# A change to a kernel

A Trainium2 kernel in Tile. Each change is traced through the code before it is run; then its result is given, and at the end why.

## The inputs

From the reference program:

~~~python
D_MODEL = 1024
BATCH = 1
SEQ = 1024
DEPTH = 1
HEAD_DIM = 64
A_Q_HEADS = 8
A_KV_HEADS = 2
B_HEADS = 8
D_MIX = (A_Q_HEADS + B_HEADS) * HEAD_DIM
A_Q_W = A_Q_HEADS * HEAD_DIM
A_KV_W = A_KV_HEADS * HEAD_DIM
B_W = B_HEADS * HEAD_DIM
D_IN = A_Q_W + 2 * A_KV_W + 3 * B_W
WINDOW = 128
BLOCK = 128
ROT_DIMS = HEAD_DIM // 4
ROPE_THETA = 500000.0
GRID_W = 64
NA_ROWS_MAX = 8
NA_COLS = 16
N_EXPERTS = 32
TOP_K = 4
D_FF = 1024
SWIGLU_LIMIT = 7.0
SWIGLU_ALPHA = 1.702
MOE_BLOCK = 128
EPS = 1e-5
NEG = -1e30
kernel_name = "hybrid_swa_natten_moe_adaln"
_first_inputs = setup_inputs
_narrow_inputs = setup_inputs
_drawn_inputs = setup_inputs
def setup_inputs(seed: int = 0) -> dict:
    key = jax.random.key(seed)
    ks = jax.random.split(key, 20)
    f32 = jnp.float32
    nrm = lambda k, shape, sc: jax.random.normal(k, shape, f32) * sc
    return {
        "x": nrm(ks[0], (BATCH, SEQ, D_MODEL), 1.0),
        "c": nrm(ks[1], (BATCH, D_MODEL), 1.0),
        "w_ada": nrm(ks[2], (DEPTH, D_MODEL, 6 * D_MODEL), D_MODEL ** -0.5),
        "b_ada": nrm(ks[3], (DEPTH, 6 * D_MODEL), 0.02),
        "w_in": nrm(ks[4], (DEPTH, D_MODEL, D_IN), D_MODEL ** -0.5),
        "sink": nrm(ks[5], (DEPTH, A_Q_HEADS), 1.0),
        "rpb": nrm(ks[6], (DEPTH, B_HEADS, 2 * NA_ROWS_MAX - 1, 2 * NA_COLS - 1), 0.5),
        "g_out_a": 1.0 + nrm(ks[7], (DEPTH, A_Q_W), 0.02),
        "g_out_b": 1.0 + nrm(ks[8], (DEPTH, B_W), 0.02),
        "w_out": nrm(ks[9], (DEPTH, D_MIX, D_MODEL), D_MIX ** -0.5),
        "w_router": nrm(ks[10], (DEPTH, D_MODEL, N_EXPERTS), D_MODEL ** -0.5),
        "b_router": nrm(ks[11], (DEPTH, N_EXPERTS), 0.01),
        "w_gate_up": nrm(ks[12], (DEPTH, N_EXPERTS, D_MODEL, 2 * D_FF), D_MODEL ** -0.5),
        "b_gate_up": nrm(ks[13], (DEPTH, N_EXPERTS, 2 * D_FF), 0.01),
        "w_down": nrm(ks[14], (DEPTH, N_EXPERTS, D_FF, D_MODEL), D_FF ** -0.5),
        "b_down": nrm(ks[15], (DEPTH, N_EXPERTS, D_MODEL), 0.01),
        "g_final": 1.0 + nrm(ks[16], (D_MODEL,), 0.02),
    }
def setup_inputs(seed=0):
    import zlib
    import numpy as np
    out = dict(_first_inputs(seed))
    spreads = {}
    factors = {}
    for name, (base, spread) in spreads.items():
        noise = np.random.default_rng([zlib.crc32(name.encode()), seed]).standard_normal(out[name].shape)
        drawn = base * np.exp(spread * noise) if base else spread * noise
        out[name] = __import__('jax').numpy.asarray(drawn.astype(out[name].dtype))
    for name, factor in factors.items():
        out[name] = (out[name] * factor).astype(out[name].dtype)
    return out
def setup_inputs(seed=0):
    out = dict(_narrow_inputs(seed))
    wider = {'sink': 6.69,
     'g_out_a': 3.14,
     'g_out_b': 3.15,
     'b_gate_up': 12.0,
     'b_down': 12.0,
     'g_final': 3.26}
    for name, times in wider.items():
        mean = out[name].mean()
        out[name] = (mean + times * (out[name] - mean)).astype(out[name].dtype)
    return out
def setup_inputs(seed=0):
    import zlib
    import numpy as np
    out = dict(_drawn_inputs(seed))
    spreads = {}
    factors = {}
    for name, (base, spread) in spreads.items():
        noise = np.random.default_rng([zlib.crc32(name.encode()), seed]).standard_normal(out[name].shape)
        drawn = base * np.exp(spread * noise) if base else spread * noise
        out[name] = __import__('jax').numpy.asarray(drawn.astype(out[name].dtype))
    for name, factor in factors.items():
        out[name] = (out[name] * factor).astype(out[name].dtype)
    return out
~~~

## The kernel

This version passes the check below. Parts that the changes do not touch are left out, as marked.

~~~python
import numpy as np
import concourse.bass as bass
from concourse import mybir
F32 = mybir.dt.float32
F32R = mybir.dt.float32r
I32 = mybir.dt.int32
U32 = mybir.dt.uint32
AF = mybir.ActivationFunctionType
ALU = mybir.AluOpType
AX = mybir.AxisListType
PSUM = bass.MemoryType.PSUM
DRAM = bass.MemoryType.DRAM
D = 1024
S = 1024
NT = 8
KD = 8
E = 32
FF = 1024
EPS = 1e-5
NEG = -1e30
LIM = 7.0
ALPHA = 1.702
PITCH = 1152
ROWS = PITCH + S
MAXITEMS = 64
STEPS = 25
# ... lines 27 to 33 stand in the diff
STEPS_AHEAD = [2, 2, 2, 2, 1, 1, 1, 1]
BEGUN = sum(STEPS_AHEAD)
LOOK = 5
SLOTS = ["ep", "wp", "lp", "lp"] + ["wp"] * 6
def visits():
    v = []
    for r, cap in enumerate(PLAN):
        off = 0
        while off < cap:
            end = min(cap, off + 512) if r or off else AHEAD
            blocks = []
            while off < end:
                n = min(128, end - off)
                blocks.append((off, n))
                off += n
            v.append(("H" if len(blocks) > 1 else "L", r, blocks))
    return v
def plain(v):
    return v[2][-1][1] <= 32 and len(v[2]) == 1
def span(v):
# ... lines 54 to 60 stand in the diff
    if kind == "g" and span(v):
        return 12 * KP * max(span(v), 256) / 2400
    return sum(block_cost(v, b[1]) for b in v[2]) + 0.12 * len(v[2])
def merged(vis):
    cost = lambda p: pe_cost(vis[p[0]], p[1])
    streams = []
    for st in "HL":
        q = []
        for n, v in enumerate(vis):
            if v[0] == st:
                q += [(n, "g", f, kh) for f in range(4) for kh in range(NP)]
                if st == "H":
                    q += [(n, "d", c, kh) for c in range(2) for kh in range(NP)]
                else:
                    q += [(n, "d", c, kh) for hh in range(2) for c in range(2)
                          for kh in range(NP // 2 * hh, NP // 2 * (hh + 1))]
        streams.append(q)
    hq, lq = streams
    out, hq = hq[:ALONE], hq[ALONE:]
    moved = lambda p: 1.45 + (0.3 * len(vis[p[0]][2]) if p[1] == "d" else 0)
    rate = sum(moved(p) for p in hq + lq) / sum(cost(p) for p in hq + lq)
    i, j, ahead = 0, 0, 0.0
    while i < len(hq) or j < len(lq):
        heavy = j >= len(lq) or (i < len(hq) and ahead >= 0)
        p = hq[i] if heavy else lq[j]
        i, j = i + heavy, j + (not heavy)
        out.append(p)
        ahead += moved(p) - cost(p) * rate
    return out
def places(seq, vis):
    M = len(seq)
    whole = lambda m: plain(vis[seq[m][0]])
    loads = {}
    for m in range(M):
        n, kind, c, kh = seq[m]
        loads.setdefault((n, kind, c, kh // 2), []).append(m)
    cooks = [(3 * (m - LOOK), 3 * m + 1, m) for m in range(M) if not whole(m)]
    spans = []
    for pair in loads.values():
        end = 3 * pair[1] + 1 if whole(pair[1]) else 3 * (pair[1] - LOOK)
        last = 3 * pair[1] if whole(pair[1]) else 3 * (pair[0] - LOOK)
        spans.append((pair[0], end, last))
    spans.sort()
    base = 3 * LOOK + 9
    used = [0] * (3 * M + 2 * base)
    room = lambda t: len(SLOTS) - 2 * (t < 3 * BEGUN - 1)
    for a, b, m in cooks:
        for t in range(a, b + 1):
            used[t + base] += 1
    first = [-10 ** 6] * 2
    jobs, s = [], -LOOK
    for m, end, last in spans:
        while True:
            a = 3 * s - 1
            if m < ALONE:
                ok = first[0] <= a
            else:
                ok = s >= BEGUN and all(used[t + base] < room(t) for t in range(a, end + 1))
            if ok:
                break
            s += 1
            assert 3 * s - 1 < last, (m, s)
        if m < ALONE:
            first = sorted([first[1], end + 1])
        for t in range(a, end + 1):
            used[t + base] += 1
        jobs.append((a, end, "load", m))
    jobs += [(a, b, "cook", m) for a, b, m in cooks]
    jobs.sort()
    free = [-10 ** 6 + i for i in range(len(SLOTS))]
    at, slot = {}, {}
    for a, end, what, m in jobs:
        if what == "load" and m < ALONE:
            able = [0, 1]
        elif a < 3 * BEGUN - 1:
            able = [i for i in range(len(SLOTS)) if SLOTS[i] != "lp" and i > 1]
        else:
            able = range(len(SLOTS))
        i = min((i for i in able if free[i] < a), key=lambda i: free[i])
        free[i] = end
        if what == "load":
            at.setdefault((a + 1) // 3, []).append((m, i))
# ... lines 143 to 145 left out
def constants():
# ... lines 147 to 169 left out
    caps = np.array(PLAN, np.float32)
# ... lines 171 to 175 left out
class Kernel:
# ... lines 177 to 182 left out
    def mm3(self, ps, lh, ll, rh, rl, start, stop):
        mm = self.nc.tensor.matmul
        mm(ps, lh, rh, start=start, stop=False)
        mm(ps, ll, rh, start=False, stop=False)
        mm(ps, lh, rl, start=False, stop=stop)
    def split(self, hi, lo, src, eng_lo=None):
        nc = self.nc
        nc.scalar.activation(hi, src, AF.Copy)
        (eng_lo or nc.vector).tensor_tensor(lo, src, hi.bitcast(F32), op=ALU.subtract)
    def run(self):
        tc, nc = self.tc, self.nc
        with tc.tile_pool(name="dr", bufs=1, space=DRAM) as dr, tc.tile_pool(name="cp", bufs=1) as cp:
# ... lines 195 to 220 left out
            self.oh = op.tile([128, KD, S], F32R, name="oh")
            self.ol = op.tile([128, KD, S], F32R, name="ol")
# ... lines 223 to 233 left out
    def proj_and_a(self):
        tc, nc = self.tc, self.nc
        V, A, P, T = nc.vector, nc.scalar, nc.gpsimd, nc.tensor
# ... lines 237 to 240 left out
        ):
            self.ps = ps
            hh = hp.tile([128, KD, S], F32R, name="hh")
            hl = hp.tile([128, KD, S], F32R, name="hl")
# ... lines 245 to 263 left out
            def keys_values(i):
# ... lines 265 to 272 left out
                kts.append(kt)
                if i:
                    k_turn(i - 1)
            with tc.tile_pool(name="xp", bufs=1) as xp, tc.manual_schedule(engines={mybir.EngineType.SP}):
# ... lines 277 to 281 left out
                for z in "0,1,w0,w1,2,w2,3,w3,4,w4,5,w5,w6,w7,6,7".split(","):
                    if z[0] == "w":
                        n = int(z[1:])
                        c, kk = divmod(n, 2)
                        w = wts[n] = xp.tile([128, 4, 512], F32, name="wa", bufs=2)
                        nc.sync.dma_start(w, self.w_ada[0, kk * 512:(kk + 1) * 512, c * 512:(c + 1) * 512]
# ... lines 288 to 301 left out
                xT = xp.tile([128, KD, S], F32, name="xT")
# ... lines 303 to 317 left out
                for c in range(4):
                    acc = xp.tile([128, 512], F32, name="acc", bufs=2)
                    for k in range(KD):
# ... lines 321 to 333 left out
                for t0, t1 in ((0, 128), (128, 256), (256, 512), (512, 768), (768, 1024)):
                    for k in range(KD):
# ... lines 336 to 339 left out
                        (P if k % 3 == 2 else V).tensor_tensor(hl[:, k, sl], x, hh[:, k, sl].bitcast(F32),
# ... lines 341 to 344 left out
            with tc.tile_pool(name="pp", bufs=1, reuse_waits="tile") as pp:
# ... lines 346 to 356 left out
                def proj(u):
                    g, i = units[u]
                    if i == 0 and g == 1:
                        wq.append(self.w_chunk(256))
# ... lines 361 to 380 left out
    def fillers(self, ccol):
        nc, pp, ps = self.nc, self.pp, self.ps
        A = nc.scalar
# ... lines 384 to 386 left out
        for n in range(2):
            ws.append(self.w_chunk(1792 + 256 if n == 0 else 768))
# ... lines 389 to 398 left out
        for m, (d, c0, sc) in enumerate(todo):
            if m + 1 < len(todo):
                ws.append(self.w_chunk(todo[m + 1][1]))
            wh, wl = ws[-2] if m + 1 < len(todo) else ws[-1]
            for f in range(2):
                for t in range(2):
                    p = ps.tile([128, 512], F32, name="pm", bufs=3)
                    fs, ts = slice(f * 128, f * 128 + 128), slice(t * 512, t * 512 + 512)
                    for k in range(KD):
# ... lines 408 to 426 left out
    def halves(self, p, sc=1.0):
        n = p.shape[1]
        hi, lo = [self.pp.tile([128, 512], F32R, name="sth", tag="st", bufs=2)[:, :n] for _ in range(2)]
        self.nc.scalar.activation(hi, p, AF.Copy, scale=sc)
        self.nc.vector.scalar_tensor_tensor(lo, p, sc, hi.bitcast(F32), op0=ALU.mult, op1=ALU.subtract)
        return hi.bitcast(F32), lo.bitcast(F32)
    def w_chunk(self, c0):
# ... lines 434 to 436 left out
        lo = pool.tile([128, KD, 256], F32R, name="wlo", bufs=bufs)
        hi = pool.tile([128, KD, 256], F32R, name="whi", bufs=bufs)
        for kk in range(2):
            ks = slice(4 * kk, 4 * kk + 4)
            raw = self.kp.tile([128, 4, 256], F32, name="wraw", bufs=2)
            self.loaded = nc.sync.dma_start(raw, self.w_in[0, kk * 512:(kk + 1) * 512, c0:c0 + 256]
                                            .rearrange("(k p) n -> p k n", p=128)).ins
            self.split(hi[:, ks, :], lo[:, ks, :], raw, nc.gpsimd if kk else nc.vector)
        return hi, lo
    def t_form(self, p, i, wh, wl, cs):
        sl = slice(i * 128, (i + 1) * 128)
        for k in range(KD):
            self.mm3(p, self.hh[:, k, sl], self.hl[:, k, sl], wh[:, k, cs], wl[:, k, cs], k == 0, k == KD - 1)
    def rope_op(self, t, i):
        P = self.nc.gpsimd
# ... lines 452 to 455 left out
        P.tensor_tensor(a, t[:, :, 0:16], rp[:, None, 0:16].to_broadcast([128, n, 16]), op=ALU.mult)
        P.tensor_tensor(b[:, :, 0:8], t[:, :, 8:16], rp[:, None, 16:24].to_broadcast([128, n, 8]), op=ALU.mult)
        P.tensor_tensor(b[:, :, 8:16], t[:, :, 0:8], rp[:, None, 24:32].to_broadcast([128, n, 8]), op=ALU.mult)
        P.tensor_tensor(t[:, :, 0:16], a, b, op=ALU.add)
# ... lines 460 to 480 left out
    def scores_a(self, unit, q):
        g, i = unit
        nc, pp, ps = self.nc, self.pp, self.ps
        V, A, T = nc.vector, nc.scalar, nc.tensor
# ... lines 485 to 510 left out
    def out_a(self, unit, s):
        g, i = unit
        nc, pp, ps = self.nc, self.pp, self.ps
        A, T = nc.scalar, nc.tensor
# ... lines 515 to 539 left out
    def ada_rest(self, ccol):
        nc, pp, ps = self.nc, self.pp, self.ps
        V = nc.vector
        for n in range(8):
            c0 = 2048 + 512 * n
            acc = pp.tile([128, 512], F32, name="aacc", bufs=1)
            for k in range(KD):
# ... lines 547 to 586 left out
    def clear(self):
# ... lines 588 to 590 left out
        for m, d in enumerate((self.d_h2, *self.d_y)):
            for r in range(0, PITCH, 128):
# ... lines 593 to 595 left out
                if m:
                    self.added[m - 1].append(w)
# ... lines 598 to 604 left out
    def squares(self, q, o, pool, first, eng=None):
        P = eng or self.nc.gpsimd
        if first:
            P.tensor_tensor(q, o, o, op=ALU.mult)
        else:
            t = pool.tile([128, 128], F32, name="osq", bufs=1)
            P.tensor_tensor(t, o, o, op=ALU.mult)
            P.tensor_tensor(q, q, t, op=ALU.add)
# ... lines 613 to 617 left out
    def ahead(self):
# ... lines 619 to 621 left out
        self.wor = [self.w_out_rows(k) for k in range(KD)]
    def w_out_rows(self, k):
        t = self.ap.tile([128, D], F32, name="wor", bufs=KD)
        self.nc.sync.dma_start(t, self.w_out[0, k * 128:(k + 1) * 128, :])
        return t
    def attention_b(self, op):
        tc, nc = self.tc, self.nc
        V, A, P, T = nc.vector, nc.scalar, nc.gpsimd, nc.tensor
# ... lines 630 to 632 left out
        ):
# ... lines 634 to 636 left out
            def keys(h):
                kh = bp.tile([128, S], F32R, name="kBh")
                kl = bp.tile([128, S], F32R, name="kBl")
                for t, d in zip((kh, kl), self.d_k):
                    for u in range(2):
                        P.dma_start(t[64 * u:64 * u + 64], d[h * 64:(h + 1) * 64, :])
                q = bp.tile([128, S], F32R, name="qB")
                P.dma_start(q, self.d_q[h * 128:(h + 1) * 128, :])
# ... lines 645 to 685 left out
            def outs(u):
# ... lines 687 to 696 left out
                if h % 2:
# ... lines 698 to 700 left out
                    if i % 4 == 3:
                        due.append((u + 2, h // 2, i - 3))
# ... lines 703 to 721 left out
    def scores_b(self, h, i, hd, s):
        nc, bp, pb = self.nc, self.bp, self.pb
        V, A, T = nc.vector, nc.scalar, nc.tensor
# ... lines 725 to 777 left out
    def out_proj(self):
        tc, nc = self.tc, self.nc
        V, A, P, T = nc.vector, nc.scalar, nc.gpsimd, nc.tensor
        idt, ones = self.idt, self.ones
        wp = tc.alloc_tile_pool(name="wo", bufs=1, reuse_waits="tile")
        wo = []
        for k in range(KD):
            raw = self.wor[k]
            hi = wp.tile([128, D], F32R, name=f"woh{k}")
            lo = wp.tile([128, D], F32R, name=f"wol{k}")
            self.split(hi, lo, raw, P if k % 3 == 2 else V)
            wo.append((hi, lo))
# ... lines 790 to 794 left out
        ):
# ... lines 796 to 803 left out
            wr = qp.tile([128, KD, 32], F32, name="wr")
# ... lines 805 to 860 left out
    def half(self, x, m):
        nc, pq, bc, wo, i = self.nc, self.pq, self.bc, self.wo, x["i"]
        V, A, P = nc.vector, nc.scalar, nc.gpsimd
# ... lines 864 to 873 left out
        (V if m else P).tensor_tensor(ya, ya, bc["gate_m"][:, cs], op=ALU.mult)
        (V if m else P).tensor_tensor(xt, xt, ya, op=ALU.add)
        A.activation(ya, xt, AF.Square, accum_out=x["ss"][:, m:m + 1])
    def mix_on(self, x, **_):
        nc, bc, i = self.nc, self.bc, x["i"]
        V, A = nc.vector, nc.scalar
# ... lines 880 to 892 left out
    def turn_h(self, x, **_):
        nc, ya = self.nc, x["ya"]
        x["ht"] = self.qp.tile([128, KD, 128], F32, name="ht", bufs=1)
# ... lines 896 to 901 left out
    def logits(self, x, wr, br, **_):
        nc = self.nc
        pr = x["pr"] = self.pq.tile([128, 512], F32, name="pr", bufs=3)
        for k in range(KD):
# ... lines 906 to 908 left out
    def top(self, x, ie, **_):
        nc, qp, pr, i = self.nc, self.qp, x["pr"], x["i"]
        V, A, P, T = nc.vector, nc.scalar, nc.gpsimd, nc.tensor
# ... lines 912 to 932 left out
    def places(self, x, macc, gd, lo32, ie, ip, **_):
        nc, qp, pr, w, oh, mk, i = self.nc, self.qp, x["pr"], x["w"], x["oh"], x["mk"], x["i"]
        V, P, T = nc.vector, nc.gpsimd, nc.tensor
# ... lines 936 to 947 left out
        for j in range(4):
            s = P.indirect_dma_start(out=self.d_l, out_offset=bass.IndirectOffsetOnAxis(ap=pi[:, j:j + 1], axis=0),
# ... lines 950 to 952 left out
            self.scat.append(s)
# ... lines 954 to 963 left out
    def first_y(self, x, bd, **_):
        nc, i = self.nc, x["i"]
        for m in range(2):
# ... lines 967 to 979 left out
            self.added[m].append(s)
    def lead(self, macc, ie, oh, e):
        nc, ep = self.nc, self.ep
        V, T, P = nc.vector, nc.tensor, nc.gpsimd
# ... lines 984 to 1003 left out
        for j in range(AHEAD // 128):
            t = ep.tile([128, 2], I32, name="ls", bufs=AHEAD // 128)
            nc.sync.dma_start(t, lv[bass.ds(reg, 1), 128 * j:128 * j + 128, :].rearrange("a s t -> (a s) t"))
            ls.append(t)
        for j in range(AHEAD // 128):
            t = ep.tile([128, D], F32, name="xg", bufs=2)
            P.indirect_dma_start(out=t, out_offset=None, in_=self.d_h2[0:PITCH + 128 * LEAD],
                                 in_offset=bass.IndirectOffsetOnAxis(ap=ls[j][:, 0:1], axis=0))
            xg.append(t)
# ... lines 1013 to 1030 left out
    def rank(self, qp, pq, macc, ie, ip, cap, oh, e):
        nc = self.nc
        V, A, P, T = nc.vector, nc.scalar, nc.gpsimd, nc.tensor
# ... lines 1034 to 1078 left out
        it = qp.tile([128, 2], F32, name="itf")
# ... lines 1080 to 1086 left out
    def experts(self):
        tc, nc = self.tc, self.nc
        V, A, P, T = nc.vector, nc.scalar, nc.gpsimd, nc.tensor
        vis = visits()
        seq = merged(vis)
        M = len(seq)
        nxt, prev = {}, {}
        for st in "HL":
            mine = [n for n, v in enumerate(vis) if v[0] == st]
# ... lines 1096 to 1104 left out
        wp = tc.alloc_tile_pool(name="wp", bufs=1, reuse_waits="tile")
# ... lines 1106 to 1109 left out
        loads_at, slot_of = places(seq, vis)
        def reg(n):
            if vis[n][1] == 0:
                return led["reg"]
            if n not in regs:
                r = vis[n][1]
# ... lines 1116 to 1120 left out
        def load(m, i):
# ... lines 1122 to 1127 left out
            for q in range(2):
                raw[n, kind, c, kh + q] = t if plain(vis[n]) else t[:, KP * q:KP * (q + 1), :]
        def cook(m):
            if plain(vis[seq[m][0]]):
                return
            w = raw.pop(seq[m])
            t = slot(slot_of[m], [128, 2, KP, 512], F32R)
            hi, lo = t[:, 0], t[:, 1]
            A.activation(hi, w, AF.Copy)
            for eng, cs in ((V, slice(0, 352)), (P, slice(352, 512))):
                eng.tensor_tensor(lo[:, :, cs], w[:, :, cs], hi[:, :, cs].bitcast(F32), op=ALU.subtract)
            cooked[m] = (hi, lo)
        def get_lists(n):
            st, r, blocks = vis[n]
            e = reg(n)
            ls = []
            for off, nt in blocks:
                t = wp.tile([128, 2], I32, name="ls" + st, bufs=12 if st == "H" else 8)
                for p0 in groups(vis[n], nt):
                    nc.sync.dma_start(t[p0:p0 + nt], lv[bass.ds(e, 1), off:off + nt, :].rearrange("a s t -> (a s) t"))
                ls.append(t)
            lists[n] = ls
        def get_bias(n):
            st = vis[n][0]
            if span(vis[n]):
                bt = led["bt"] if n == 0 else self.bias_rows(reg(n))
                pt = scratch(n == 0)
                T.transpose(pt[:, 0:16], bt, self.idt[:16, :16])
                bias = wp.tile([128, 16], F32, name="biasC", bufs=2)
                V.tensor_copy(bias[:, 0:8], pt[:, 0:8])
                V.tensor_scalar(bias[:, 8:16], pt[:, 8:16], 1.0, None, op0=ALU.add)
                biases[n] = bias
                return
            bias = lp.tile([128, 2048], F32, name="bias" + st)
            nc.sync.dma_start(bias[0:1, :], self.b_gate_up[0][bass.ds(reg(n), 1), :])
            P.partition_broadcast(bias, bias[0:1, :])
            biases[n] = bias
        def get_rows(n, j):
            st, r, blocks = vis[n]
            off, nt = blocks[j]
            ls = lists[n][j]
            xg = self.ep.tile([128, D], F32, name="xg", bufs=2)
            P.indirect_dma_start(out=xg[:nt], out_offset=None, in_=self.d_h2,
                                 in_offset=bass.IndirectOffsetOnAxis(ap=ls[:nt, 0:1], axis=0))
            blk.setdefault(n, []).append(dict(n=n, j=j, nt=nt, ls=ls, xg=xg))
        def scratch(early=False):
            if early:
                return ph.tile([128, 512], F32, name="accH", bufs=4)
            return pw.tile([128, 512], F32, name="pt", bufs=2)
        def turn(src, dst, nt, k0, early=False):
            n = src.shape[1] // 128
            hi, lo = dst
            step = 512 // nt
            for m in range(0, n, step):
                c = min(step, n - m)
                pt = scratch(early)
                for k in range(c):
                    T.transpose(pt[:, k * nt:(k + 1) * nt], src[:, (m + k) * 128:(m + k + 1) * 128],
                                self.idt[:nt, :nt])
                pt = pt[:, :c * nt].rearrange("p (k t) -> p k t", k=c)
                if lo is None:
                    V.tensor_copy(hi[:, k0 + m:k0 + m + c, :], pt)
                else:
                    self.split(hi[:, k0 + m:k0 + m + c, :], lo[:, k0 + m:k0 + m + c, :], pt)
        def parts(name, n):
            st, r, blocks = vis[n]
            if st == "H":
                t = wp.tile([128, 2 * KD * WIDE], F32R, name=name + st)
            else:
                t = lp.tile([128, 2048], F32R, name=name + st)
            sp = span(vis[n])
            out, at = [], 0
            if plain(vis[n]):
                w = t.bitcast(F32)[:, 0:KD * 32].rearrange("p (k t) -> p k t", k=KD)
                return w, [(w, w, None)]
            if sp and name == "x":
                w = t[:, 0:2 * KD * sp].rearrange("p (u k t) -> p u k t", u=2, k=KD)
                return w, [(None, w[:, 0, :, o - blocks[0][0]:o - blocks[0][0] + nt],
                            w[:, 1, :, o - blocks[0][0]:o - blocks[0][0] + nt]) for o, nt in blocks]
            full = sum(b[1] for b in blocks if b[1] > 64)
            w = t[:, 0:2 * KD * full].rearrange("p (u k t) -> p u k t", u=2, k=KD) if full else None
            for o, nt in blocks:
                if nt > 64:
# ... lines 1211 to 1218 stand in the diff
            if j == 0:
                xs[n] = parts("x", n)
            turn(b["xg"][:b["nt"]], xs[n][1][j][1:], b["nt"], 0, n == 0)
        def glu_w(n, f, j, pg, pu):
            sp = span(vis[n])
            if f == j == 0:
                hs[n] = parts("h", n)
            kk = 2 * f + j
            bc = biases[n]
            g = wp.tile([128, 512], F32, name="t", bufs=3)[:, :sp]
            a = wp.tile([128, 512], F32, name="sg", bufs=2)[:, :sp]
            u = wp.tile([128, 512], F32, name="t", bufs=3)[:, :sp]
            V.tensor_scalar(g, pg[:, :sp], bc[:, kk:kk + 1], LIM, op0=ALU.add, op1=ALU.min)
            A.activation(a, g, AF.Sigmoid, scale=ALPHA)
            V.tensor_scalar(u, pu[:, :sp], bc[:, 8 + kk:9 + kk], LIM + 1.0, op0=ALU.add, op1=ALU.min)
            V.tensor_tensor(a, a, g, op=ALU.mult)
            V.scalar_tensor_tensor(a, u, 1.0 - LIM, a, op0=ALU.max, op1=ALU.mult)
            w, blocks = hs[n]
            full = w.shape[3]
            self.split(w[:, 0, kk, :full], w[:, 1, kk, :full], a[:, :full])
            if full < sp:
                _, hi, lo = blocks[-1]
                self.split(hi[:, kk, :], lo[:, kk, :], a[:, full:])
        def glu(b, p, f):
            nt = b["nt"]
            if len(late) == 4:
                settle(*late[0][1:3])
            t = wp.tile([128, 512], F32, name="t", bufs=3)[:nt]
            a = wp.tile([128, 256], F32, name="a", bufs=4)[:nt]
            bv = biases[b["n"]].rearrange("p (u n) -> p u n", u=2)[:, :, 256 * f:256 * f + 256]
            t2 = t.rearrange("p (u n) -> p u n", u=2)
            *more, o = groups(vis[b["n"]], nt)
            V.tensor_tensor(t2, p[o:o + nt].rearrange("p (u n) -> p u n", u=2), bv[o:o + nt], op=ALU.add)
            for o in more:
                V.tensor_tensor(t, p[o:o + nt], t, op=ALU.add)
            V.tensor_scalar(t[:, 0:256], t[:, 0:256], LIM, None, op0=ALU.min)
            V.tensor_scalar(t[:, 256:512], t[:, 256:512], LIM, -LIM, op0=ALU.min, op1=ALU.max)
            A.activation(a, t[:, 0:256], AF.Sigmoid, scale=ALPHA)
            V.tensor_tensor(a, a, t[:, 0:256], op=ALU.mult)
            V.scalar_tensor_tensor(a, t[:, 256:512], 1.0, a, op0=ALU.add, op1=ALU.mult)
            if f == b["j"] == 0:
                hs[b["n"]] = parts("h", b["n"])
            late.append((self.pe_time + 8.0, b, f, a))
        def settle(b=None, f=-1):
            for x in list(late):
                if x[0] <= self.pe_time or (x[1] is b and x[2] <= f):
                    late.remove(x)
                    turn(x[3], hs[x[1]["n"]][1][x[1]["j"]][1:], x[1]["nt"], 2 * x[2])
        def leave(b, p, c):
            nt = b["nt"]
            yt = lp.tile([128, 512], F32, name="y", bufs=3)
            y = yt[:nt]
            g = b["ls"].bitcast(F32)[:, 1:2]
            *more, o = groups(vis[b["n"]], nt)
            gf = self.gf[:nt, 512 * c:512 * c + 512]
            if not more:
                V.scalar_tensor_tensor(y, p[:nt], g[:nt], gf, op0=ALU.mult, op1=ALU.mult)
            else:
                A.activation(y, p[o:o + nt], AF.Copy, scale=g[o:o + nt])
                for o in more:
                    V.scalar_tensor_tensor(y, p[o:o + nt], g[o:o + nt], y, op0=ALU.mult, op1=ALU.add)
                P.tensor_tensor(y, y, gf, op=ALU.mult)
            s = P.indirect_dma_start(
                out=self.d_y[c], out_offset=bass.IndirectOffsetOnAxis(ap=b["ls"][:nt, 0:1], axis=0),
                in_=y, in_offset=None, compute_op=ALU.add)
            mine, before = b["mates"][c]
            others = [o for o in self.added[c] if o not in mine]
            before += others
            for o in mine:
                tc.declare_no_dep(s.ins, o.ins, reason="other rows")
            for o in before:
                tc.add_manual_dep(s.ins, o.ins.name, mybir.DependencyInfo(
                    mybir.DependencyClass.Sync, mybir.DependencyReason.DATA), reason="accumulation")
            mine.append(s)
            self.added[c] = [o for o in self.added[c] if o in mine] + [s]
        def mm(m):
            n, kind, c, kh = seq[m]
            st = vis[n][0]
            hi, lo = cooked.pop(m) if not plain(vis[n]) else (raw.pop(seq[m]), None)
            if plain(vis[n]) and kh % 2 == 0:
                return
            mm = T.matmul
            def bank():
                if st == "H":
                    return ph.tile([128, 512], F32, name="accH", bufs=4)
                return pw.tile([128, 512], F32, name="accL", bufs=2)
            if kind == "g" and span(vis[n]):
                sp = span(vis[n])
                x = xs[n][0]
                if kh == 0:
                    accs[n] = [bank() for _ in range(4)]
                for j in range(2):
                    for u in range(2):
                        ws = slice(256 * u + 128 * j, 256 * u + 128 * j + 128)
                        p = accs[n][2 * j + u][:, :sp]
                        for k in range(KP):
                            kk = KP * kh + k
                            mm(p, hi[:, k, ws], x[:, 0, kk, :], start=kk == 0, stop=False)
                            mm(p, hi[:, k, ws], x[:, 1, kk, :], start=False, stop=False)
                            mm(p, lo[:, k, ws], x[:, 0, kk, :], start=False, stop=kk == 7)
                    if kh == NP - 1:
                        glu_w(n, c, j, accs[n][2 * j], accs[n][2 * j + 1])
                self.pe_time += pe_cost(vis[n], "g")
                settle()
                return
            for b in blk[n]:
                nt = b["nt"]
                if kind == "d":
                    settle(b, (KP * kh + KP - 1) // 2)
                if ("p", kind, c) not in b:
                    b["p", kind, c] = bank()
                p = b["p", kind, c]
                w, lh, ll = (xs if kind == "g" else hs)[n][1][b["j"]]
                if nt > 64:
                    for k in range(KP):
                        kk = KP * kh + k
                        self.mm3(p[:nt], lh[:, kk, :], ll[:, kk, :], hi[:, k, :], lo[:, k, :], kk == 0, kk == 7)
                elif plain(vis[n]):
                    for k in range(4):
# ... lines 1338 to 1350 stand in the diff
                    (glu if kind == "g" else leave)(b, p, c)
        first = [min(n for n, v in enumerate(vis) if v[0] == st) for st in "HL"]
        todo = {}
        blk[0] = [dict(n=0, j=j, nt=128, ls=led["ls"][j], xg=led["xg"][j], mates=no_mates()) for j in range(AHEAD // 128)]
        for b in blk[0]:
            xform(b)
            b["mates"] = blk[0][0]["mates"]
        get_bias(0)
        for m in range(-LOOK, M):
            if m == BEGUN:
                lp = pools["lp"] = tc.alloc_tile_pool(name="lp", bufs=1, side="right", reuse_waits="tile")
                pw = tc.alloc_tile_pool(name="pw", bufs=1, space=PSUM, reuse_waits="tile")
            for j, i in loads_at.get(m, []):
                load(j, i)
            if m < 0:
                cook(m + LOOK)
                continue
            if m == BEGUN:
                n = first[1]
                get_lists(n)
                for j in range(len(vis[n][2])):
                    get_rows(n, j)
                    xform(blk[n][j])
                get_bias(n)
                mates = no_mates()
                for b in blk[n]:
                    b["mates"] = mates
                for n in first:
                    get_lists(nxt[n])
            n, kind, c, kh = seq[m]
            if m + LOOK < M:
                cook(m + LOOK)
            mm(m)
            if m < BEGUN:
                yield
            if n in nxt:
                q = nxt[n]
                nb = len(vis[q][2])
                at = todo.setdefault(n, 0)
                if kind == "g" and c == 3 and kh == NP - 2:
                    if q in nxt:
                        get_lists(nxt[q])
                    get_rows(q, 0)
                if kind == "d":
                    if at < nb:
                        if at + 1 < nb:
                            get_rows(q, at + 1)
                        xform(blk[q][at])
                    if at == 0:
                        get_bias(q)
                    if at == 2 * NP - 1:
                        mates = no_mates()
                        for b in blk[q]:
                            b["mates"] = mates
                    todo[n] = at + 1
        for p in (pw, lp, ph, wp):
            p.release()
    def rest(self):
        tc, nc = self.tc, self.nc
        V, A, P, T = nc.vector, nc.scalar, nc.gpsimd, nc.tensor
        with (
            tc.tile_pool(name="rp", bufs=1) as rp,
            tc.tile_pool(name="pr", bufs=1, space=PSUM) as pr,
        ):
            end = nc.values_load(self.n_i[0:1, 0:1], min_val=0, max_val=MAXITEMS)
            nc.sync.dma_start(self.d_it, self.iti)
            with tc.For_i(0, end, 1) as i:
                it = rp.tile([1, 2], I32, name="it")
                nc.sync.dma_start(it, self.d_it[bass.ds(i, 1), :])
                e = nc.sync.value_load(it[0:1, 0:1], min_val=0, max_val=E - 1)
                off = nc.sync.value_load(it[0:1, 1:2], min_val=0, max_val=PITCH - 128)
                ls = rp.tile([128, 2], I32, name="ls")
                lv = self.d_l.rearrange("(e s) t -> e s t", e=E)
                nc.sync.dma_start(ls, lv[bass.ds(e, 1), bass.ds(off, 128), :].rearrange("a s t -> (a s) t"))
                bias = rp.tile([128, 2048], F32, name="bias")
                nc.sync.dma_start(bias[0:1, :], self.b_gate_up[0][bass.ds(e, 1), :])
                P.partition_broadcast(bias, bias[0:1, :])
                x = rp.tile([128, D], F32, name="x")
                P.indirect_dma_start(out=x, out_offset=None, in_=self.d_h2,
                                     in_offset=bass.IndirectOffsetOnAxis(ap=ls[:, 0:1], axis=0))
                h = rp.tile([128, FF], F32, name="h")
                def transposed(src):
                    t = rp.tile([128, KD, 128], F32, name="t", bufs=2)
# ... lines 1434 to 1441 left out
                for f in range(4):
                    w = rp.tile([128, KD, 512], F32, name="w", bufs=2)
# ... lines 1444 to 1449 left out
                    for k in range(KD):
                        T.matmul(p, xt[:, k, :], w[:, k, :], start=k == 0, stop=k == KD - 1)
# ... lines 1452 to 1462 left out
                for c in range(2):
                    w = rp.tile([128, KD, 512], F32, name="w", bufs=2)
# ... lines 1465 to 1467 left out
                    for k in range(KD):
                        T.matmul(p, ht[:, k, :], w[:, k, :], start=k == 0, stop=k == KD - 1)
                    A.activation(y[:, 512 * c:512 * c + 512], p, AF.Copy, scale=ls.bitcast(F32)[:, 1:2])
                V.tensor_tensor(y, y, self.gf, op=ALU.mult)
                for c in range(2):
                    P.indirect_dma_start(out=self.d_y[c], out_offset=bass.IndirectOffsetOnAxis(ap=ls[:, 0:1], axis=0),
                                         in_=y[:, 512 * c:512 * c + 512], in_offset=None, compute_op=ALU.add)
    def finish(self, yp, gn):
        nc = self.nc
        V, A = nc.vector, nc.scalar
# ... lines 1478 to 1509 left out
~~~

## The check

Each version is built for the chip and then run in the instruction-level simulator with its race detector on. The run must end, and the outputs must be finite and agree with the reference within bounds. A version can fail by a data race, a semaphore race, a deadlock, NaN or inf, wrong values, a read of memory that it has not written, or a refusal by the build. The simulator fills memory that was never written with NaN and refuses most reads of bytes that still belong to an earlier tile. Tile gives a tile its slot at its first write; tiles of one tag take their slots in the order in which the code first writes them, while other ready work may be reordered; a deadlock over slots is found when the kernel is built.

## Change 1, to the kernel above

~~~diff
--- before.py
+++ after.py
@@ -27,7 +27,8 @@
 WIDE = 464
 KP = 2
 NP = 8 // KP
-PLAN = [576, 464, 448, 320, 288, 256, 256, 256, 192, 192] + [128] * 8 + [64] * 7 + [32] * 7
+PLAN = [568, 456, 428, 300, 276, 256, 248, 208, 176, 144, 128, 120, 112, 96, 96, 72, 72, 72,
+        56, 56, 48, 48, 40, 40, 40] + [32] * 7
 LEAD = 4
 AHEAD = 256
 ALONE = 32
@@ -54,7 +55,7 @@
     n = sum(b[1] for b in v[2])
     return n if n >= 256 else 0
 def groups(v, nt):
-    return (0, 32, 64, 96) if plain(v) else (0, nt) if nt <= 64 else (0,)
+    return (0, 32, 64, 96) if plain(v) else (0, 32) if nt <= 32 else (0, 64) if nt <= 64 else (0,)
 def block_cost(v, nt):
     return KP * (0.65 if nt > 64 else 0.25 if plain(v) else 0.44)
 def pe_cost(v, kind):
@@ -1211,8 +1212,11 @@
                     out.append((None, w[:, 0, :, at:at + nt], w[:, 1, :, at:at + nt]))
                     at += nt
                 else:
-                    q = t[:, 2 * KD * full:2 * KD * full + 2 * KD * nt].rearrange("p (k t) -> p k t", k=KD)
-                    out.append((q, q[:, :, 0:nt], q[:, :, nt:2 * nt]))
+                    lo = groups(vis[n], nt)[1]
+                    q = t[:, 2 * KD * full:2 * KD * full + KD * (lo + nt)].rearrange("p (k t) -> p k t", k=KD)
+                    if nt < lo:
+                        P.memset(q[:, :, nt:lo].bitcast(F32), 0.0)
+                    out.append((q, q[:, :, 0:nt], q[:, :, lo:lo + nt]))
             return w, out
         def xform(b):
             n, j = b["n"], b["j"]
@@ -1338,13 +1342,14 @@
                         kk = KP * (kh - 1) + k
                         mm(p[32 * k:32 * k + nt], w[:, kk, :], hi[:, k, :], start=kk < 4, stop=kk >= 4)
                 else:
+                    both = groups(vis[n], nt)[1] + nt
                     for k in range(KP):
                         kk = KP * kh + k
                         if kk < 7:
-                            mm(p[:2 * nt], w[:, kk, :], hi[:, k, :], start=kk == 0, stop=False)
+                            mm(p[:both], w[:, kk, :], hi[:, k, :], start=kk == 0, stop=False)
                         mm(p[:nt], lh[:, kk, :], lo[:, k, :], start=False, stop=False)
                         if kk == 7:
-                            mm(p[:2 * nt], w[:, kk, :], hi[:, k, :], start=False, stop=True)
+                            mm(p[:both], w[:, kk, :], hi[:, k, :], start=False, stop=True)
                 self.pe_time += block_cost(vis[n], nt)
                 settle()
                 if kh == NP - 1:
~~~

### Trace

1. Hunks in order.
- PLAN: 32 capacities, many no longer multiples of 32. It feeds `visits()`, `caps`, list offsets, and the merge and slot planner.
- `groups`: for blocks of 64 rows or fewer, the second row group now starts at 32 or 64 instead of at `nt`. It touches `ls` rows, PSUM rows and bias rows.
- `parts`: the small block's view `q` becomes `[128, 8, lo+nt]`, with a Pool memset of columns `nt:lo`. Tags `xH`, `hH`, `xL`, `hL`.
- `mm`: the joint matmul writes `p[:both]`, with both = group start + nt.

2. PLAN has 25 explicit entries plus seven 32s, which is 32, matching `E = 32`.
Visits by hand, r=0: (0,128),(128,128), then 128,128,56. r=1: 128×3+72. r=2: 128×3+44. r=3: 128,128,44. r=4: 128,128,20. r=5: 128,128. r=6: 128,120. r=7: 128,80. r=8: 128,48. r=9: 128,16.
Then single blocks: 128, 120, 112, 96, 96, 72×3, then 56, 56, 48, 48, 40×3, then seven 32s.
The old plan also gave 11 H visits with block counts 2,3,4,4,3,3,2,2,2,2,2 and 22 L visits. The two sequences hold the same pieces.

3. Do the list tiles still fit? `lsH` has 12 slots. The largest three consecutive visits are 3+4+4 or 4+4+3, that is 11, as before. `lsL` has one block per visit. This closes on equal counts.

4. Does the planner's `assert 3 * s - 1 < last` still hold? Piece counts are the same. `block_cost` looks only at nt > 64 and plain, and each block keeps its class except the second block of r=6, which stays above 64.
Span costs move slightly: 4.64 to 4.56 for r=1, 4.48 to 4.28 for r=2. The visits r=6 and r=7 lose their span (248 and 208 are below 256), going from 2.56 to 2.84 per piece.
Each cook holds a slot for 3·5+2 = 17 of the 3-tick steps, so about six of ten slots; four remain for loads, each feeding two pieces. The order shifts a little and that slack remains. It is not simulated to the end, so a small refusal risk stays.

5. Is the loss of span at r=6 and r=7 safe? Those visits now go through `glu`, with `biasH` and one bank per block. The old r=8 and r=9 (192) already took that road.
`biasH` has one buffer. `get_bias(q)` runs in `if kind == "d"` with `at == 0`, after every `glu` of the previous visit was written, so the refill follows the readers in code order.
Banks: two at a time of four `accH`. `late` is cut at four by `if len(late) == 4: settle(...)` before the next `a` tile of four is taken. `x` for r=6 takes 2·8·248 = 3968 of 7424 elements. Closed.

6. Does the small view fit its tile? H tile: 2·8·464 = 7424 elements. r=2 `h`: full 384 gives 6144, plus 8·(64+44) = 864, total 7008. r=1 has tail 72, so full 456 gives 7296. r=0, second visit: 4096 + 8·120 = 5056. r=9: 2048 + 8·(32+16) = 2432. L tile of 2048: nt=56 needs 8·120 = 960; nt=128 needs 2048. All fit.

7. Shapes in `turn` with the new sizes: `step = 512 // nt`. nt=72: 7 then 1, at most 504 columns. nt=80: 6 then 2, 480 columns. nt=96: 5 then 3, 480. nt=120: 4 and 4, 480. nt=44 or 16: all 8 at once. For `a`, two chunks. Each transposed group stays within 512 fp32, one bank by the Trainium skill's PSUM page. Closed.

8. Are all stationary columns written before the joint matmul? nt=44: `q[:, :, 0:44]` by the scalar copy, `q[:, :, 64:108]` by the subtract in `split`, `q[:, :, 44:64]` by `P.memset(q[:, :, nt:lo].bitcast(F32), 0.0)`. `w[:, kk, :]` is 108 wide and `both` = 64+44 = 108, so `p[:108]` matches. nt=20: 32+20 = 52. nt=16: 48. nt=56: 120. At nt=32 in the plain visits this branch is not taken.
All three ranges lie in one tile, so Tile orders the matmul after them. Without the memset the gap would be NaN or bytes that still belong to an earlier tile; that line closes it.

9. Is the memset legal? Pool writes SBUF only, 4-byte elements, partitions from 0, three dims. Zero has the same bits in F32 and F32R. The written columns are then an operand of an F32R matmul; whether the builder wants a producer of that dtype is not shown by any printed line, and the Trainium skill does not say. This is left as a risk, not a finding.

10. Can the memset stall Pool for ever, as the tile's first writer? For `hH` of visit q it waits for the down matmuls of visit n, all written earlier. For `x` it waits for the g matmuls of n, written before n's d phase, where `xform(blk[q][at])` sits. Nothing those matmuls need is written later on Pool: their cooks come at `cook(m + LOOK)`, earlier. In-order Pool then makes progress. No cycle is found.

11. Accumulation bits for nt=44: the first `mm(p[:both], ..., start=kk == 0)` clears and sets quadrants 0 to 3 (108 rows). `mm(p[:nt], lh, lo)` then adds on quadrants 0 and 1. Its 44 rows lie in quadrants whose bits are set, and rows 44:64 keep their zeros. For nt=20, the joint write covers quadrants 0 and 1, and the low product adds in quadrant 0. PSUM's per-quadrant bit rule gives correct sums. At kk=7 the low product comes before the joint stop matmul, and TensorE writes land in issue order.

12. Do readers pick the right rows? `glu`: `*more, o = groups(...)` gives o=64, more=[0]. `p[64:108]` + `bv[64:108]`, then `p[0:44]` + t. Bias is broadcast to all 128 partitions. One PSUM tensor input per VectorE instruction, and only one SBUF input, so the two-quadrant hang clause does not apply.
`leave` reads `g[64:108]`; `get_lists` loads `t[p0:p0 + nt]` for p0 in (0, 64), so those gates were written. Row starts are 32 with at most 32 rows, or 64 with at most 56. Indirect DMAs use `ls[:nt]` and write `xg[:nt]`, the only rows transposed.

13. `glu_w` tail: r=4 has sp=276 and full=256; `blocks[-1]` gives views of 20 columns against `a[:, 256:276]`, 20 wide. r=2: 44 against 428−384. r=1: full equals sp, so the tail is skipped. Closed.

14. Overflow: the sum of capacities falls from 4944 to 4380, above 1024·4 = 4096 assignments. An expert above its capacity goes to `rest()`. Its 128-row blocks start at the capacity, up to `PITCH - 128` = 1024, and items number at most 32 + 4096/128 = 64 = MAXITEMS. Old capacities such as 288 were not multiples of 128 either. The arithmetic in `rank` is left out, so no finding rests on it.

15. No fault follows from the printed lines. The riskiest new access is the joint matmul's read of the gap columns, closed by the `P.memset` before them. What remains is a refusal by the build, from the memset's dtype or the planner's assertion; wrong values through the unseen capacity arithmetic are less likely. The forecast is a pass.

Verdict before the run: it passes the check (chance of passing: 77 in 100).

### Result

The version passed the check.

## Why change 1 passed

A near version was refused by the build:

~~~text
AssertionError: memset: ap has dtype dt.float32r, which MEMSET cannot write (the compiler back end fails NEFF generation with NCC_IXCG864, an ISA check); memset a float32 bitcast of the access pattern instead, ap.bitcast(dt.float32), which fills it with the constant's float32 bits (a float32r matmul truncates the low 12 mantissa bits of whatever the tile holds)
  line 1388, in experts: mm(m)
  line 1324, in mm: glu_w(n, c, j, accs[n][2 * j], accs[n][2 * j + 1])
  line 1229, in glu_w: hs[n] = parts("h", n)
  line 1218, in parts: P.memset(q[:, :, nt:lo], 0.0)
~~~

From that version to this one:

~~~diff
--- before.py
+++ after.py
@@ -1216,5 +1216,5 @@
                     q = t[:, 2 * KD * full:2 * KD * full + KD * (lo + nt)].rearrange("p (k t) -> p k t", k=KD)
                     if nt < lo:
-                        P.memset(q[:, :, nt:lo], 0.0)
+                        P.memset(q[:, :, nt:lo].bitcast(F32), 0.0)
                     out.append((q, q[:, :, 0:nt], q[:, :, lo:lo + nt]))
             return w, out
~~~

The new `PLAN` leaves short tails such as 44, 20 and 56 rows. `groups` starts the second half at 32 or 64, so `q` has a gap that neither half fills: columns 44 to 64 for nt=44. Yet `mm(p[:both], w[:, kk, :], hi[:, k, :], ...)` takes all 108 columns as stationary operand. The easiest break is that gap.

`P.memset(q[:, :, nt:lo].bitcast(F32), 0.0)` keeps it right twice over. It writes the gap before the matmul, in the same tile, and it writes it in a dtype that MEMSET can write. The near version had the same fill without `.bitcast(F32)`; the build refused it with "ap has dtype dt.float32r, which MEMSET cannot write", reached from `hs[n] = parts("h", n)`. That rule comes from the message. That run does not show what an unfilled gap does; a refused or NaN read is likely, not run.

The zeros give rows 44 to 64 of `p` zero products, and no reader takes them: `leave` reads `p[0:44]` and `p[64:108]`. `glu` reads the two halves of its own short blocks in the same way. The low product into `p[:nt]` adds where the first joint matmul set the bits, by the PSUM page's rule per quadrant and column. Starts at 32 and 64 also keep the read groups on quadrant boundaries for the unaligned tails.

On a chip. No chip run of this version is shown, and a pass in the simulator leaves that open.

The trace in hindsight. The forecast was right. Step 8 decided it: the three ranges cover all `lo + nt` columns, and the memset is one of them. Step 4 has one false count: "17 of the 3-tick steps". From 3·(m−5) to 3m+1 is 17 ticks, fewer than six such steps; "about six of ten slots" still follows. Its exception for the second block of r=6 is none: 120 rows there, like 80 at r=7, stay above 64, so every block keeps its class. Step 12 takes nt=44 through `glu`, but the 44-row tails belong to r=2 and r=3, whose spans of 428 and 300 send the g phase through `glu_w`. Outside the plain visits, the short blocks that `glu` meets have 16, 40, 48 or 56 rows, with the second half at 32 or 64, so the step's conclusion holds.

Step 9 left the memset's dtype open. The near version's message settles that a float32r memset is refused, and this pass settles that the bitcast form feeding the F32R matmul is accepted. The pass also settles the planner's assertion, not simulated to the end in step 4. Step 14's claim that overflow blocks "start at the capacity" rested on left-out lines of `rank`. Step 8's "would be NaN" remains not run.

To carry over. When row groups are padded to a quadrant start, check that every stationary column between the halves is written before the joint matmul, and that a memset filling a float32r tile goes through a float32 bitcast.
